# A change to a kernel

A Trainium2 kernel in raw Bass. Each change is traced through the code before it is run; then its result is given, and at the end why.

## The inputs

From the reference program:

~~~python
D_MODEL = 1024
BATCH = 1
SEQ = 512
DEPTH = 2
N_A = DEPTH // 2
N_B = DEPTH - N_A
DIFF_HEADS = 8
DIFF_HEAD_DIM = 64
DIFF_V_DIM = 2 * DIFF_HEAD_DIM
DIFF_QK_WIDTH = DIFF_HEADS * 2 * DIFF_HEAD_DIM
DIFF_V_WIDTH = DIFF_HEADS * DIFF_V_DIM
MLA_HEADS = 8
MLA_NOPE = 128
MLA_ROPE = 64
MLA_V = 128
Q_LORA = 384
KV_LORA = 256
D_FF = 4 * D_MODEL
ROPE_THETA = 10000.0
EPS = 1e-6
SUBLN_EPS = 1e-5
Q_BLOCK = 128
DEPTH_2 = 1
HEAD_DIM = 64
MIX_WIDTH = D_MODEL
GROUP_WIDTH = MIX_WIDTH // 4
CONV_WIDTH = 3
POOL_WINDOWS = (2, 4, 8, 16)
POOL_GROUP = GROUP_WIDTH // len(POOL_WINDOWS)
DSA_HEADS = GROUP_WIDTH // HEAD_DIM
IDX_HEADS = 8
IDX_DIM = 64
DSA_TOPK_MAX = 256
MOBA_HEADS = GROUP_WIDTH // HEAD_DIM
MOBA_BLOCK = 256
MOBA_TOPB_MAX = 3
REL_BUCKETS = 32
REL_MAX_DIST = 128
N_ATTN_HEADS = DSA_HEADS + MOBA_HEADS
D_FF_2 = -(-8 * D_MODEL // (3 * 256)) * 256
PLE_DIM = 256
MOBA_Q_BLOCK = 64
RMS_EPS = 1e-6
IN_COLS = sum(SPLIT_SIZES)
_drawn_inputs = setup_inputs
def setup_inputs(seed=0):
    out = dict(first_inputs(seed))
    for name, value in second_inputs(seed + 1).items():
        if name != "x":
            out[name + "_2"] = value
    return out
def setup_inputs(seed=0):
    import zlib
    import numpy as np
    out = dict(_drawn_inputs(seed))
    spreads = {}
    factors = {'lambda_q2': 8.0,
     'kv_in_norm_g': 7.063,
     'kv_norm_g': 7.062,
     'q_norm_g': 8.0,
     'pool_scale_2': 2.68,
     'g_ple_2': 23.573}
    for name, (base, spread) in spreads.items():
        noise = np.random.default_rng([zlib.crc32(name.encode()), seed]).standard_normal(out[name].shape)
        drawn = base * np.exp(spread * noise) if base else spread * noise
        out[name] = __import__('jax').numpy.asarray(drawn.astype(out[name].dtype))
    for name, factor in factors.items():
        out[name] = (out[name] * factor).astype(out[name].dtype)
    return out
~~~

## The kernel

This version passes the check below. Parts that the changes do not touch are left out, as marked.

~~~python
from contextlib import ExitStack
import numpy as np
import concourse.bass as bass
from concourse import mybir
F32 = mybir.dt.float32
F32R = mybir.dt.float32r
BF16 = mybir.dt.bfloat16
ALU = mybir.AluOpType
ACT = mybir.ActivationFunctionType
AX = mybir.AxisListType
P = 128
S = 512
QT = S // P
D = 1024
KD = D // P
CHUNK = 2048
HEADS = 8
# ... lines 18 to 27 left out
    at = 0
# ... lines 29 to 41 left out
C, T = {}, {}
# ... lines 43 to 45 left out
        C[name], T[name] = c, t
# ... lines 47 to 74 left out
GU_TILES = (8, 8, 6)
HID2 = 2 * 8 * ROUNDS
N_SILU = sum(GU_TILES)
# ... lines 78 to 84 stand in the diff
T_CK, T_CV, T_DQ, T_DK = (T["w_in2"] + j for j in (8, 18, 28, 30))
def _t_job(jb, i):
    pair, par = jb // 2, jb % 2
# ... lines 88 to 109 left out
def build(nc, wst, xT, gains, cos, sin, ident_in, mask_in, lam, pT_in, tab_in, buckets_in, pool_w_in, pool_fix_in, outT):
    ctx = ExitStack()
    with ctx:
        def sem(name):
            return ctx.enter_context(nc.semaphore(name))
        base = [(nc.sbuf_base + 31) // 32 * 32]
        top = nc.sbuf_usable_end
        def at(name, shape, dt, offset):
            return nc.alloc_sbuf_tensor_at(name, shape, dt, offset=offset)
# ... lines 119 to 125 left out
        raw = [sb(f"raw{s}", [P, CHUNK]) for s in range(2)]
        whi = [sb(f"whi{s}", [P, CHUNK], F32R) for s in range(2)]
# ... lines 128 to 132 left out
        xb_hi, xb_lo = xb[:, :, 0, :], xb[:, :, 1, :]
        cos_t, sin_t = sb("cos_t", [P, S]), sb("sin_t", [P, S])
        rstd_at = base[0]
        rstd_f = sb("rstd_f", [P, S])
# ... lines 137 to 158 left out
        G = base[0]
        K = 1024
        qk_raw = [at(f"qk_raw{j}", [P, 2, 2, S], F32, xb_at + (16 + 8 * j) * K) for j in range(2)]
        v_tok = at("v_tok", [P, QT, D], F32, G)
        stage = [at(f"stage{s}", [P, 2, S], F32, G + (16 + 4 * s) * K) for s in range(2)]
# ... lines 164 to 197 left out
        probs2 = [at(f"probs2{s}", [P, ROWLEN], F32, G + o * K) for s, o in enumerate((0, 5, 59, 10))]
        pT_pair = at("pT_pair", [P, 2 * ROWLEN // P, P], F32, xa_at + 6 * K)
        pool_w = at("pool_w", [P, 2, P], F32, xa_at + 31 * K)
        gate_t, silu_t, up_t, hid_t = (at(n, [P, 2, S], F32, G + 4 * K * j)
# ... lines 202 to 207 stand in the diff
        JOBS = [(dq2, dk2, dv, hd) for hd in range(4)] + [(cq2, ck2, cv, hd) for hd in range(4)]
        scratch = nc.dram_tensor("bias_scratch", (HEADS, P * ROWS), F32, kind="Internal").ap()
        rows_view = scratch.rearrange("h (p x) -> h p x", p=P)
# ... lines 211 to 238 left out
        ps = [ctx.enter_context(nc.psum_tensor(f"ps{b}", [P, S], F32)) for b in range(8)]
        STAT, BC, PT0, O_PS, OT = ps[6], ps[7], 4, ps[6], ps[7]
        MLA_O = PAIR_O = (ps[6], ps[7])
        PT = [ps[PT0 + b][:, col:col + P * (i + 1)] for i, (b, col) in enumerate(((0, 0), (1, 0), (0, P), (1, 0)))]
        raw_full = [sem(f"raw_full{s}") for s in range(2)]
        whi_done = sem("whi_done")
        wlo_done = sem("wlo_done")
        tile_done = sem("tile_done")
        bank_free = [sem(f"bank_free{b}") for b in range(4)]
        first_full = sem("first_full")
# ... lines 249 to 254 stand in the diff
        gain_loaded = sem("gain_loaded")
        buckets_loaded = sem("buckets_loaded")
        dve_const = sem("dve_const")
# ... lines 258 to 266 left out
        rstd_t_done = sem("rstd_t_done")
        bc_done = sem("bc_done")
        rstd_f_done = sem("rstd_f_done")
# ... lines 270 to 291 left out
        o_done = sem("o_done")
# ... lines 293 to 325 left out
        silu_done = sem("silu_done")
# ... lines 327 to 337 left out
        X = dict(qkv=0, diff_o=8, mlp0=16, dkv=24, dq=32, ckv=40, cq=42, mla_o=45, mlp1=53, w_in=61, mix=69, p=77, ffn=79, ple=87)
# ... lines 339 to 347 left out
        def _(sp):
# ... lines 349 to 370 left out
            sp.dma_start(raw[0][:, FIRST], wst[0][:, FIRST]).then_inc(first_full, 16)
            load_x(0)
            load_x(1)
            sp.dma_start(raw[0][:, SECOND], wst[0][:, SECOND]).then_inc(raw_full[0], 16)
# ... lines 375 to 401 left out
            for n in range(HEADS):
# ... lines 403 to 405 left out
                if n >= 2:
                    sp.wait_ge(tile_done, T["mla"] + 4 * (n - 1))
# ... lines 408 to 413 left out
                if n >= 2:
                    sp.wait_ge(o_done, HEADS + n - 1)
                sp.dma_start(mla_v[par][:, :, :], v_tok2[:, :, P * n:P * n + P]).then_inc(v_full[par], 16)
            load_pairs(C["wo_b"] + 2, C["mlp1"] + 1)
            sp.wait_ge(tile_done, T["wo_b"] + 1)
# ... lines 419 to 423 left out
            sp.wait_ge(tile_done, T["w_in"])
# ... lines 425 to 430 left out
            sp.wait_ge(tile_done, T["w_out"] + 1)
# ... lines 432 to 436 left out
            for j, half in enumerate(HALVES):
                sp.wait_ge(y_done, KD + j)
                sp.dma_start(out_view[:, KD - 1, half], h[:, KD - 1, half]).then_inc(out_done, 16)
            sp.wait_ge(out_done, 16 * (KD + 1))
        @block.tensor
        def _(pe):
            def products(out, lhs_hi, lhs_lo, rhs_hi, rhs_lo, first, last):
                pe.matmul(out, lhs_hi, rhs_hi, start=first, stop=False)
                pe.matmul(out, lhs_hi, rhs_lo, start=False, stop=False)
                return pe.matmul(out, lhs_lo, rhs_hi, start=False, stop=last)
            def bank_ready(t, per=0, i=0):
# ... lines 448 to 456 stand in the diff
                for a0 in range(0, n, 2):
                    pair = range(a0, min(a0 + 2, n))
# ... lines 459 to 474 stand in the diff
                                pe.matmul(out, w_lo[:, k, m], xhi[:, k, :], start=False, stop=False)
                                continue
                            mm = products(out, w_hi[:, k, m], w_lo[:, k, m], xhi[:, k, :], xlo[:, k, :],
                                          k == 0, k == kt - 1)
                            if k == kt - 1:
                                mm.then_inc(tile_done, 1)
                    for k in range(kt if late else 0):
                        pe.wait_ge(fresh[1], fresh[2] + k + 1)
                        for a in pair:
                            m = slice((a_from + a) * P, (a_from + a + 1) * P)
                            mm = pe.matmul(ps[(t0 + a) % 4][:, :], w_hi[:, k, m], xlo[:, k, :], start=False, stop=(k == kt - 1))
                            if k == kt - 1:
# ... lines 487 to 512 stand in the diff
                            mm = pe.matmul(out, w_hi[:, k, m], xlo[:, k, :], start=False, stop=(k == KD - 1))
                            if k == KD - 1:
                                mm.then_inc(tile_done, 1)
            def tokens(slot, c, t0, xhi, xlo, per=0, i=0, parts=(0, 1)):
                pe.wait_ge(wlo_done, c + 1)
                w_hi = whi[slot][:, :].rearrange("p (k m) -> p k m", k=KD)
                w_lo = wlo[slot][:, :].rearrange("p (k m) -> p k m", k=KD)
                for u in parts:
                    bank_ready(t0 + u, per, i)
                    for half in range(2):
# ... lines 523 to 527 left out
                    mm.then_inc(tile_done, 1)
            def stat(n):
                pe.wait_ge(ssq_done, SSQ[n + 1])
                for q in range(QT):
                    mm = pe.matmul(STAT[:, q:q + 1], ssq[:, q * P:(q + 1) * P], ones[:, :], start=True, stop=True)
                mm.then_inc(stat_done, 1)
            def broadcast(n, src=None):
                if src is None:
                    pe.wait_ge(rstd_t_done, n + 1)
                    src = rstd_t[:, 4 * n:4 * n + 4]
                for q in range(QT):
                    mm = pe.matmul(BC[:, q * P:(q + 1) * P], src[:, q:q + 1].to_broadcast([P, P]), ident[:, :],
                                   start=True, stop=True)
                mm.then_inc(bc_done, 1)
# ... lines 542 to 548 left out
            def linear(stage, pairs, xhi, xlo, fresh, norm=None, hook=None):
                c, t = C[stage], T[stage]
                features(c % 2, c, t, xhi, xlo, fresh=fresh, hook=hook)
                features((c + 1) % 2, c + 1, t + 2, xhi, xlo,
                         hook=(lambda k: late_rstd(norm, k)) if norm is not None else None)
# ... lines 554 to 560 left out
            def mlp(stage, norm, xhi, xlo, hhi, hlo, x0, hid0, rows=False):
                c, t = C[stage], T[stage]
                def one_round(r, first):
                    for u in range(4):
                        hook = None
                        if first and u == 1:
                            hook = lambda k: broadcast(norm) if k == 4 else None
                        elif first and u == 2 and rows:
                            bias_by_distance()
                        features((c + u) % 2, c + u + 8 * r, t + 2 * u, xhi, xlo, per=16, i=r, hook=hook,
                                 fresh=(xh_done, xl_done, x0) if first and u == 0 else None)
                        if first and u == 0:
                            stat(norm)
                    for d in range(4):
                        features((c + d) % 2, c + 4 + d + 8 * r, t + 8 + 2 * d, hhi, hlo, per=16, i=r,
                                 fresh=(hid_hi, hid_lo, hid0 + 8 * r) if d == 0 else None)
# ... lines 577 to 606 left out
            def qkv_part(c, u, halves):
                if u == 0 and 0 in halves:
                    pe.wait_ge(wlo_done, c + 1)
                w_hi, w_lo = (w[c % 2][:, :].rearrange("p (k m) -> p k m", k=KD) for w in (whi, wlo))
# ... lines 611 to 682 left out
            def out_part(u, ks):
                c, t = C["wo_a"] + u, T["wo_a"] + 2 * u
                w_hi, w_lo = (w[c % 2][:, :].rearrange("p (k m) -> p k m", k=KD) for w in (whi, wlo))
# ... lines 686 to 698 left out
            def out_last():
                k, t = KD - 1, T["wo_a"]
                pe.wait_ge(xh_done, X["diff_o"] + KD)
                for part in (0, 1):
                    if part:
                        pe.wait_ge(xl_done, X["diff_o"] + KD)
                    for u in range(2):
                        w_hi, w_lo = (w[(C["wo_a"] + u) % 2][:, :].rearrange("p (k m) -> p k m", k=KD)[:, k, :] for w in (whi, wlo))
# ... lines 707 to 757 left out
            features(c % 2, c, t, ckv_hi, ckv_lo, kt=2, cols=1024, n=8,
                     fresh=(xh_done, xl_done, X["ckv"]),
                     pair_hook=lambda a: broadcast(3) if a == 2 else None)
            pe.wait_ge(wlo_done, c + 2)
            stat(4)
            w_hi, w_lo = (w[(c + 1) % 2][:, :].rearrange("p (k m) -> p k m", k=2) for w in (whi, wlo))
            for q in range(QT):
                for half in range(2):
                    tt = t + 8 + 2 * q + half
                    bank_ready(tt)
                    for k in range(2):
                        rows, cols = slice(q * P, q * P + P), slice(512 * half, 512 * half + 512)
# ... lines 770 to 774 left out
            for u in range(3):
                features((c + u) % 2, c + u, t + 4 * u, cq_hi, cq_lo, kt=3, cols=512, n=4,
                         fresh=(xh_done, xl_done, X["cq"]) if u == 0 else None)
# ... lines 778 to 830 left out
            def final_rstd(k):
                if k == 4:
                    pe.wait_ge(rstd_f_done, 7)
# ... lines 834 to 841 left out
            def index_scores(i):
                for hd in range(IDX_HEADS):
# ... lines 844 to 850 left out
                    pe.matmul(ps[tt % 4][:, 0:P * (i + 1)], iq[rows, hd // 2, P * i:P * i + P],
                              (ik_iw, ik_odd)[hd % 2][rows, 0:P * (i + 1)], start=True, stop=True).then_inc(tile_done, 1)
            def scores2(pair, tiles):
                jobs = (2 * pair, 2 * pair + 1)
                for i in tiles:
# ... lines 856 to 860 left out
                    for jb in jobs:
# ... lines 862 to 866 left out
                        if not chosen:
                            mm.then_inc(tile_done, 1)
                for i in tiles:
                    if pair >= 2 and i >= 1:
                        pe.wait_ge(sel_done, i)
                        for jb in jobs:
                            pe.matmul(ps[T_JOB[jb][i] % 4][:, 0:P * (i + 1)], ident_b[:, :],
                                      sel[:, IDX_OFF[i]:IDX_OFF[i] + P * (i + 1)], start=False, stop=True)\
                                .then_inc(tile_done, 1)
            def weighted2(pair):
                if pair in (0, 2):
                    for tile in V_TILES[pair // 2]:
                        pe.wait_ge(bank_free[tile % 4], tile // 4 + 1)
                if pair >= 2:
                    pe.wait_ge(xl_done, X["mix"] + MIX_PAIR[pair - 2] + 1)
                pe.wait_ge(ptc_done, 4 * (2 * HEADS + 2 * pair + 2))
                for kt in range(QT):
                    for jb in (2 * pair, 2 * pair + 1):
                        _, _, v, hd = JOBS[jb]
                        half, first = slice(64 * (jb % 2), 64 * (jb % 2) + 64), pair_keys(jb, kt)
                        mm = pe.matmul(PAIR_O[pair % 2][half, P * kt:S], v[:, kt, 64 * hd:64 * hd + 64],
                                       pT_pair[:, first:first + QT - kt, :].rearrange("p k q -> p (k q)"), start=(kt == 0), stop=(kt == QT - 1))
                mm.then_inc(o_done, 1)
# ... lines 890 to 897 left out
            features((c + 1) % 2, c + 3, T_DK, xb_hi, xb_lo)
            scores2(0, (0, 1))
            tokens(c % 2, c + 4, T_DV[0], xb_hi, xb_lo, parts=(0,))
            scores2(0, (2, 3))
            tokens(c % 2, c + 4, T_DV[1] - 1, xb_hi, xb_lo, parts=(1,))
            for jb in range(8):
                ready = lambda j, i: (pn_done, 4 * (HEADS + jb) + j + 1)
                transposes(probs2[PROBS2[jb]], ready, 2 * HEADS + jb, (0, 1, 2), jb % 2)
                if jb < 6:
                    scores2(jb // 2 + 1, (2,) if jb % 2 else (0,))
# ... lines 908 to 915 stand in the diff
                    for a in range(2):
# ... lines 917 to 922 stand in the diff
                for a in range(2):
                    features(c % 2, c, t0 + a, xa_hi, xa_lo, kt=kt, n=1, a_from=a)
            c, t = C["w_out"], T["w_out"]
            features(c % 2, c, t, xa_hi, xa_lo, fresh=(xh_done, xl_done, X["mix"]))
            for u in (1, 2):
                features((c + u) % 2, c + u, t + 2 * u, xa_hi, xa_lo)
# ... lines 929 to 937 stand in the diff
            def gate_up(r, n, first):
# ... lines 939 to 945 stand in the diff
                c, t = C[f"dn{r}"], T[f"dn{r}"]
                for s in range(2):
                    features((c + s) % 2, c + s, t + 2 * s, xa_hi, xa_lo, kt=n,
                             fresh=(hid_hi, hid_lo, HID2 + 8 * r) if s == 0 else None)
                features(c % 2, c + 2, t + 4, xa_hi, xa_lo, kt=n)
                if r < len(GU_TILES) - 1:
                    features((c + 1) % 2, c + 3, t + 6, xa_hi, xa_lo, kt=n)
                else:
                    one_by_one(c + 3, t + 6, n)
            for r, n in enumerate(GU_TILES):
                gate_up(r, n, r == 0)
                down(r, n)
# ... lines 958 to 964 stand in the diff
            for j, half in enumerate(HALVES):
                bank_ready(t + 7 + j)
                for k in range(KD):
                    mm = products(ps[(t + 7 + j) % 4][:, 0:S // 2], w_hi[:, k, :], w_lo[:, k, :],
                                  xb_hi[:, k, half], xb_lo[:, k, half], k == 0, k == KD - 1)
                mm.then_inc(tile_done, 1)
        @block.scalar
        def _(act):
            def hi(c0, j, t_before):
                slot = c0 % 2
                act.wait_ge(raw_full[slot], 16 * (c0 // 2 + 1) + 8 * j)
                if not isinstance(t_before, int) or t_before > 0:
                    act.wait_ge(tile_done, t_before)
                act.activation(whi[slot][:, :], raw[slot][:, :], ACT.Copy).then_inc(whi_done, 1)
            def bank_out(t, per=0, i=0):
                act.wait_ge(bank_free[t % 4], t // 4 + 1 + (per // 4) * i)
            def x_hi(dst, src, scale):
                act.activation(dst, src, ACT.Copy, scale=scale).then_inc(xh_done, 1)
# ... lines 983 to 986 left out
            act.activation(whi[0][:, FIRST], raw[0][:, FIRST], ACT.Copy).then_inc(first_hi, 1)
            act.wait_ge(gain_loaded, 16)
            for k in range(KD):
                if k == 4:
                    act.wait_ge(raw_full[0], 16)
                    act.activation(whi[0][:, SECOND], raw[0][:, SECOND], ACT.Copy).then_inc(whi_done, 1)
# ... lines 993 to 1003 left out
            def take_v(c, u):
                b = CHUNK_BANKS[c] + u
                act.wait_ge(tile_done, 2 * c + u + 1)
# ... lines 1007 to 1013 left out
            act.wait_ge(rstd_t_done, 1)
# ... lines 1015 to 1028 left out
            def copy_pT(pT, par, n):
                for j, i in enumerate(TR_ORDER):
                    act.wait_ge(tr_done, 4 * n + TR_BANK[j])
                    if j == 0 and not (isinstance(n, int) and n < 2):
                        act.wait_ge(o_done, n - 1)
                    act.activation(pT[par][:, OFF[i]:OFF[i] + P * (i + 1)], PT[i],
                                   ACT.Copy).then_inc(ptc_done, 1)
            def diff_copy_o(par, n):
                act.wait_ge(o_done, n + 1)
                if not (isinstance(n, int) and n < 2):
                    act.wait_ge(ot_done, n - 1)
                act.activation(o_raw[par][:, :, :].rearrange("p a b -> p (a b)"), O_PS[:, :],
                               ACT.Copy).then_inc(oc_done, 1)
# ... lines 1042 to 1180 left out
            def mla_hi(par, n):
                act.wait_ge(o_done, HEADS + n + 1)
# ... lines 1183 to 1201 left out
            def index_relu(i):
                for hd in range(IDX_HEADS):
                    j, tt = IDX_HEADS * (i - 1) + hd, T_IDX[i] + hd
                    act.wait_ge(tile_done, tt + 1)
# ... lines 1206 to 1209 left out
            def take_tokens(dst, tiles, first=0):
                for u, tt in enumerate(tiles, first):
                    act.wait_ge(tile_done, tt + 1)
# ... lines 1213 to 1229 left out
            def copy_pT2(jb):
                n = 2 * HEADS + jb
                for j, i in enumerate(TR_ORDER):
                    act.wait_ge(tr_done, 4 * n + TR_BANK[j])
                    if j == 0 and jb >= 2:
                        act.wait_ge(o_done, 2 * HEADS + jb // 2)
                    act.activation(pT_pair[:, pair_rows(jb, i), :], PT[i].rearrange("p (k q) -> p k q", q=P),
                                   ACT.Copy).then_inc(ptc_done, 1)
            def normalise2(jb):
                act.wait_ge(ri_done, 2 * HEADS + jb + 1)
                for i in TR_ORDER:
                    row = probs2[PROBS2[jb]][:, OFF[i]:OFF[i] + P * (i + 1)]
                    act.activation(row, row, ACT.Copy, scale=rinv[:, jb % 2, i:i + 1]).then_inc(pn_done, 1)
            def pair_hi(pair):
                act.wait_ge(o_done, 2 * HEADS + pair + 1)
# ... lines 1245 to 1251 left out
            hi(c + 1, 0, T["w_in2"])
            index_relu(2)
            hi(c + 2, 0, T_CK + 2)
            take_tokens(cv, (T_CV, T_CV + 1))
            index_relu(3)
            hi(c + 3, 0, T_CV + 2)
            hi(c + 4, 0, T_DQ + 2)
            exp2(0, (0, 1))
# ... lines 1260 to 1280 stand in the diff
            conv_hi(0)
            pair_hi(3)
            conv_hi(1)
            def take_copy(dst, tt, square=None):
                act.wait_ge(tile_done, tt + 1)
                if square is not None:
                    act.activation(square, ps[tt % 4][:, :], ACT.Square).then_inc(sq_done, 1)
                act.activation(dst, ps[tt % 4][:, :], ACT.Copy).then_inc(bank_free[tt % 4], 1)
            c, t = C["w_out"], T["w_out"]
            for u in range(4):
                hi(c + u + 1, 0, t + 2 * u)
                if u == 2:
                    act.wait_ge(p_full, 16)
                    for a in range(2):
# ... lines 1295 to 1304 stand in the diff
                    act.wait_ge(done, len(order) * n0 + order.index(k) + 1)
# ... lines 1306 to 1324 stand in the diff
                    for s in range(2):
# ... lines 1326 to 1333 stand in the diff
                pair(0, first=(r == 0))
                with act.Fori(1, n // 2) as i:
                    pair(i)
            def down(r):
                c, t = C[f"dn{r}"], T[f"dn{r}"]
                for u in range(4):
                    hi(c + u + 1, 0, t + 2 * u)
                    for a in range(2):
                        if r == 0:
                            take_copy(branch[:, 2 * u + a, :], t + 2 * u + a)
                        elif r == len(GU_TILES) - 1:
                            bank_out(t + 2 * u + a)
                            act.activation(squares2[:, 2 * u + a, :], branch[:, 2 * u + a, :], ACT.Square).then_inc(sq_done, 1)
# ... lines 1347 to 1356 stand in the diff
                for a in range(2):
# ... lines 1358 to 1366 stand in the diff
                bank_out(t + KD - 1 + j)
                act.activation(silu_t[:, 1, half], gate_t[:, 1, half], ACT.Sigmoid).then_inc(silu_done, 1)
        @block.vector
        def _(dve):
            def lo(c, slot):
                dve.wait_ge(whi_done, c + 1)
                dve.tensor_tensor(wlo[slot][:, :], raw[slot][:, :], whi[slot][:, :].bitcast(F32),
                                  ALU.subtract).then_inc(wlo_done, 1)
# ... lines 1375 to 1378 left out
            def sum_squares(squares, n):
                dve.wait_ge(sq_done, SQ[n] + KD)
                dve.tensor_tensor(squares[:, 0:4, :], squares[:, 0:4, :], squares[:, 4:8, :], ALU.add).then_inc(ssq_done, 1)
                dve.wait_ge(ssq_done, SSQ[n] + 1)
# ... lines 1383 to 1401 stand in the diff
            dve.memset(ones[:, :], 1.0)
            dve.memset(half_neg[:, :], -0.5).then_inc(dve_const, 1)
            for part, done, made in ((FIRST, first_hi, first_lo), (SECOND, whi_done, wlo_done)):
                dve.wait_ge(done, 1)
                dve.tensor_tensor(wlo[0][:, part], raw[0][:, part], whi[0][:, part].bitcast(F32), ALU.subtract).then_inc(made, 1)
# ... lines 1407 to 1409 left out
            lo(1, 1)
            sum_squares(squares0, 0)
            dve.wait_ge(const_loaded, 16 * len(consts))
            for j in range(2):
                dve.tensor_tensor_reduce(out=lam_in[:, 2 * j, :], in0=lam_in[:, 2 * j, :],
                                         in1=lam_in[:, 2 * j + 1, :], scale=1.0, scalar=0.0, op0=ALU.mult,
                                         op1=ALU.add, accum_out=lam_ab[:, j:j + 1]).then_inc(lam_done, 1)
            dve.wait_ge(lam_exp, 1)
            dve.scalar_tensor_tensor(out=neg_lam[:, :], in0=lam_ab[:, 3:4], scalar=-LAMBDA_INIT, in1=lam_ab[:, 2:3],
                                     op0=ALU.add, op1=ALU.subtract).then_inc(dve_const, 1)
# ... lines 1420 to 1823 left out
            for jb in range(8):
# ... lines 1825 to 1839 left out
                if jb % 2 == 0 and jb:
                    if jb == 2:
                        dve.wait_ge(wlo_done, POOL_LO[1])
# ... lines 1843 to 1870 left out
            for a in range(2):
                x_lo(p_lo[:, a, :], p_raw[:, a, :], 1.0, p_hi[:, a, :], X["p"] + a)
            def onto_residual(n, gname, gnext, x0, n0, c_next):
                for k in (KD - 2, KD - 1):
                    dve.wait_ge(sq_done, SQ[n] + k + 1)
                    dve.wait_ge(ssq_done, SSQ[n] + k - 1)
                    dve.tensor_tensor(ssq[:, :], ssq[:, :], squares2[:, k, :], ALU.add).then_inc(ssq_done, 1)
                mean_square(n, D)
                dve.wait_ge(rstd_t_done, n + 1)
                lo_halves(c_next, (0,))
                dve.wait_ge(bc_done, n + 1)
# ... lines 1882 to 1896 stand in the diff
            dve.wait_ge(x2_done, 1)
            onto_residual(8, "mix_post", "ffn_pre", X["ffn"], 0, C["proj0"] + 1)
            def gate_up(r, n, first):
                c, t = C[f"gu{r}"], T[f"gu{r}"]
                def pair(i):
                    for s in range(2):
                        j = HID2 + 8 * r + 2 * i + s
                        if not (first and isinstance(i, int)):
# ... lines 1905 to 1915 stand in the diff
                        dve.tensor_tensor(gate_t[:, s, :], ps[tt % 4][:, :], rstd_f[:, :], ALU.mult)\
                            .then_inc(bank_free[tt % 4], 1)
                        tile_ready(tt + 1, 4, i)
                        dve.tensor_tensor(up_t[:, s, :], ps[(tt + 1) % 4][:, :], rstd_f[:, :], ALU.mult)\
                            .then_inc(bank_free[(tt + 1) % 4], 1)
                pair(0)
                with dve.Fori(1, n // 2) as i:
                    pair(i)
            def down(r):
                c, t = C[f"dn{r}"], T[f"dn{r}"]
                for u in range(4):
                    lo(c + u + 1, (c + u + 1) % 2)
                    for a in range(2):
# ... lines 1929 to 1935 left out
                        dve.tensor_tensor(branch[:, k, :], ps[tt % 4][:, :], branch[:, k, :], ALU.add)\
                            .then_inc(bank_free[tt % 4], 1)
            for r, n in enumerate(GU_TILES):
                gate_up(r, n, r == 0)
                down(r)
            onto_residual(10, "ffn_post", "ple", X["ple"], 1, C["proj1"] + 1)
            c, t = C["ple"], T["ple"]
            def add_gated(k):
# ... lines 1944 to 1964 stand in the diff
                        add_gated(2 * u - 2 + a)
            k = KD - 2
            dve.wait_ge(silu_done, N_SILU + k + 1)
# ... lines 1968 to 1971 left out
            for j, half in enumerate(HALVES):
# ... lines 1973 to 1976 left out
                dve.wait_ge(silu_done, N_SILU + k + j + 1)
# ... lines 1978 to 1980 left out
                dve.tensor_tensor(h[:, k, half], h[:, k, half], projected[:, k, half], ALU.add).then_inc(y_done, 1)
        @block.gpsimd
        def _(pool):
            def square_tile(src, k, n):
                if k == 0:
                    pool.tensor_tensor(ssq[:, :], src, src, ALU.mult).then_inc(sq_done, 1)
                else:
# ... lines 1988 to 1991 left out
                    pool.tensor_tensor(ssq[:, :], ssq[:, :], sq_tmp[:, :], ALU.add).then_inc(ssq_done, 1)
            def rstd(n):
                pool.wait_ge(ms_done, n + 1)
                pool.tensor_tensor(rstd_t[:, 4 * n:4 * n + 4], ms_t[:, 4 * n:4 * n + 4], half_neg[:, :], ALU.pow).then_inc(rstd_t_done, 1)
            def add_squares(squares, n, last=KD):
                for k in range(1, last):
# ... lines 1998 to 2000 left out
                    pool.tensor_tensor(ssq[:, :], squares[:, 0, :] if k == 1 else ssq[:, :], squares[:, k, :],
                                       ALU.add).then_inc(ssq_done, 1)
# ... lines 2003 to 2005 left out
            def rope(t, dst1, dst2, rope_tmp, per=0, i=0):
                b = (t + 1) % 4
                pool.wait_ge(bank_free[b], (t + 1) // 4 + 1 + (per // 4) * i)
                pool.tensor_tensor(dst1, dst1, rope_tmp[:, 0, :], ALU.subtract)
                pool.tensor_tensor(dst2, dst2, rope_tmp[:, 1, :], ALU.add).then_inc(rope_done, 1)
            def rope_add(c):
# ... lines 2012 to 2014 left out
                pool.tensor_tensor(raw_qk[:, 1, s, :], raw_qk[:, 1, s, :], rope_odd[:, :], ALU.add).then_inc(rope_done, 1)
# ... lines 2016 to 2140 left out
def pack_weights(inp):
    chunks = []
    def put(w, cols, k_tiles=KD):
# ... lines 2144 to 2155 left out
    for j in range(4):
        for part in range(2):
            cols = [part * D + 64 * (4 * j + comp) + 32 * half + r
# ... lines 2159 to 2169 left out
    for part in range(2):
# ... lines 2171 to 2173 left out
    for part in range(2):
# ... lines 2175 to 2178 left out
    at = dict(a_in=0, a_c=256, a_b=512, pv=768, cq=1024, ck=1280, cv=1536, iq=1792, ik=2304, iw=2368, dq=2376, dk=2632, dv=2888)
# ... lines 2180 to 2185 left out
    for tiles, first in ((MIX_CONV, 0), (MIX_POOL, 2), (MIX_PAIR[2:], 4), (MIX_PAIR[:2], 6)):
        order[list(tiles)] = first, first + 1
    put_all(wo[order].reshape(D, D))
    proj, gate_up, down = inp["w_ple_proj_2"][0], inp["w_gate_up_2"][0], inp["w_down_2"][0]
# ... lines 2190 to 2252 left out
~~~

## The check

Each version is built for the chip and then run in the instruction-level simulator with its race detector on. The run must end, and the outputs must be finite and agree with the reference within bounds. A version can fail by a data race, a semaphore race, a deadlock, NaN or inf, wrong values, a read of memory that it has not written, or a refusal by the build. The simulator fills memory that was never written with NaN and refuses most reads of bytes that still belong to an earlier tile.

## Change 1, to the kernel above

~~~diff
--- before.py
+++ after.py
@@ -78,7 +78,8 @@
 WARM = 18
 FIRST, SECOND = slice(0, KD // 2 * 256), slice(KD // 2 * 256, KD * 256)
 HALVES = (slice(0, S // 2), slice(S // 2, S))
-RES_DVE, RES_POOL = (0, 2, 4, 7), (1, 3, 5, 6)
+RES_DVE, RES_POOL = (0, 3, 5, 7), (1, 2, 4, 6)
+AHEAD = {1: (0, 1), 3: (2,), 4: (3,)}
 POOL_GROUPS = ((0, slice(0, 64), 0, 2), (0, slice(64, 128), 1, 4), (1, slice(0, 64), 2, 8), (1, slice(64, 128), 3, 16))
 POOL_STEPS = (2, 2, 6, 6)
 T_IDX = [None] + [T["w_in2"] + 10 * j for j in range(3)]
@@ -202,6 +203,7 @@
                                        for j, n in enumerate(("gate_t", "silu_t", "up_t", "hid_t")))
         squares2 = at("squares2", [P, KD, S], F32, G)
         p_raw = at("p_raw", [P, 2, S], F32, G + 20 * K)
+        raw_tiles = at("raw_tiles", [P, 2, S], F32, G + 20 * K)
         p_hi, p_lo = (at(n, [P, 2, S], F32R, G + (24 + 4 * j) * K) for j, n in enumerate(("p_hi", "p_lo")))
         branch = at("branch", [P, KD, S], F32, G + 32 * K)
         projected = at("projected", [P, KD, S], F32, G + 48 * K)
@@ -249,6 +251,8 @@
         first_hi = sem("first_hi")
         first_lo = sem("first_lo")
         half_lo = sem("half_lo")
+        half_hi = sem("half_hi")
+        raw_scaled = sem("raw_scaled")
         zeros_done = sem("zeros_done")
         x_loaded = [sem(f"x_loaded{i}") for i in range(4)]
         const_loaded = sem("const_loaded")
@@ -448,9 +452,11 @@
                 if not isinstance(i, int) or t // 4 + (per // 4) * i > 0:
                     pe.wait_ge(bank_free[t % 4], t // 4 + (per // 4) * i)
             def features(slot, c, t0, xhi, xlo, kt=KD, cols=256, n=2, a_from=0, per=0, i=0, fresh=None,
-                         hook=None, pair_hook=None):
+                         hook=None, pair_hook=None, half=None):
                 if isinstance(c, int) and c == 0:
                     pe.wait_ge(first_lo, 1)
+                elif half is not None:
+                    pe.wait_ge(half_lo, half)
                 else:
                     pe.wait_ge(wlo_done, c + 1)
                 w_hi, w_lo = (w[slot][:, 0:kt * cols].rearrange("p (k m) -> p k m", k=kt) for w in (whi, wlo))
@@ -459,16 +465,18 @@
                     late = fresh is not None and a0 == 0
                     if pair_hook is not None:
                         pair_hook(a0)
-                    for a in pair:
-                        bank_ready(t0 + a, per, i)
                     for k in range(kt):
                         if isinstance(c, int) and c == 0 and k == KD // 2:
                             pe.wait_ge(wlo_done, 1)
+                        if half is not None and k == KD // 2:
+                            pe.wait_ge(wlo_done, c + 1)
                         if hook is not None:
                             hook(k)
                         if late:
                             pe.wait_ge(fresh[0], fresh[2] + k + 1)
                         for a in pair:
+                            if k == 0:
+                                bank_ready(t0 + a, per, i)
                             out, m = ps[(t0 + a) % 4][:, :], slice((a_from + a) * P, (a_from + a + 1) * P)
                             if late:
                                 pe.matmul(out, w_hi[:, k, m], xhi[:, k, :], start=(k == 0), stop=False)
@@ -487,26 +495,40 @@
                                 mm.then_inc(tile_done, 1)
             def features_two(c, t0, xhi, xlo, fresh, norm, n0):
                 parts = [[w[(c + j) % 2][:, :].rearrange("p (k m) -> p k m", k=KD) for w in (whi, wlo)] for j in range(2)]
-                for j, (w_hi, w_lo) in enumerate(parts):
-                    pe.wait_ge(half_lo, 2 * n0 + j + 1)
+                def by_high(j, k, part, start=False):
                     for a in range(2):
-                        bank_ready(t0 + 2 * j + a)
-                    for k in range(KD):
-                        if k == KD // 2:
-                            pe.wait_ge(wlo_done, c + j + 1)
-                        if j == 0:
-                            pe.wait_ge(fresh[0], fresh[2] + k + 1)
-                        for a in range(2):
-                            out, m = ps[(t0 + 2 * j + a) % 4][:, :], slice(a * P, (a + 1) * P)
-                            pe.matmul(out, w_hi[:, k, m], xhi[:, k, :], start=(k == 0), stop=False)
-                            pe.matmul(out, w_lo[:, k, m], xhi[:, k, :], start=False, stop=False)
+                        pe.matmul(ps[(t0 + 2 * j + a) % 4][:, :], parts[j][part][:, k, a * P:(a + 1) * P], xhi[:, k, :],
+                                  start=start, stop=False)
+                pe.wait_ge(half_lo, 3 * n0 + 1)
+                for a in range(2):
+                    bank_ready(t0 + a)
+                for k in range(KD):
+                    if k == KD // 2:
+                        pe.wait_ge(wlo_done, c + 1)
+                    pe.wait_ge(fresh[0], fresh[2] + k + 1)
+                    by_high(0, k, 0, k == 0)
+                    by_high(0, k, 1)
+                    for later in AHEAD.get(k, ()):
+                        if later == 0:
+                            pe.wait_ge(half_hi, 2 * n0 + 1)
+                            for a in range(2):
+                                bank_ready(t0 + 2 + a)
+                        by_high(1, later, 0, later == 0)
+                pe.wait_ge(whi_done, c + 2)
+                for k in range(KD // 2, KD):
+                    by_high(1, k, 0)
+                pe.wait_ge(half_lo, 3 * n0 + 2)
+                for k in range(KD):
+                    if k == KD // 2:
+                        pe.wait_ge(wlo_done, c + 2)
+                    by_high(1, k, 1)
                 for j, (w_hi, _) in enumerate(parts):
                     for k in range(KD):
                         if j == 0:
-                            if k == KD - 2:
-                                stat(norm)
                             pe.wait_ge(fresh[1], fresh[2] + k + 1)
-                        elif k == 2:
+                        elif k == 3:
+                            stat(norm)
+                        elif k == 6:
                             broadcast(norm)
                         for a in range(2):
                             out, m = ps[(t0 + 2 * j + a) % 4][:, :], slice(a * P, (a + 1) * P)
@@ -908,8 +930,6 @@
                 transposes(probs2[PROBS2[jb]], ready, 2 * HEADS + jb, (3,), jb % 2)
                 if jb < 6:
                     scores2(jb // 2 + 1, (3,) if jb % 2 else (1,))
-                if jb % 2:
-                    weighted2(jb // 2)
                 if jb == 7:
                     pe.wait_ge(pool_d_done, 4)
                     pe.wait_ge(poolw_full, 16)
@@ -917,6 +937,8 @@
                         bank_ready(T_POOL + a)
                         pe.matmul(ps[(T_POOL + a) % 4][:, :], pool_w[:, a, :], pool_d[:, a, :], start=True, stop=True)\
                             .then_inc(tile_done, 1)
+                if jb % 2:
+                    weighted2(jb // 2)
                 u = C["att2"] + jb // 2
                 features(u % 2, u, T_PROJ[jb], xb_hi, xb_lo, n=1, a_from=jb % 2)
             def one_by_one(c, t0, kt):
@@ -929,9 +951,14 @@
             one_by_one(c + 3, t + 6, KD)
             def proj(u):
                 c, t = C[f"proj{u}"], T[f"proj{u}"]
-                features(c % 2, c, t, p_hi, p_lo, kt=2, cols=512, hook=lambda k: stat(8 + 2 * u) if k == 1 else None)
-                features(c % 2, c, t + 2, p_hi, p_lo, kt=2, cols=512, a_from=2,
-                         hook=lambda k: broadcast(8 + 2 * u) if k == 0 else None)
+                features(c % 2, c, t, p_hi, p_lo, kt=2, cols=512,
+                         hook=lambda k: stat(8 + 2 * u) if k == 1 and u == 0 else None)
+                for a in range(2):
+                    if a == u:
+                        broadcast(8 + 2 * u)
+                    elif a < u:
+                        stat(8 + 2 * u)
+                    features(c % 2, c, t + 2 + a, p_hi, p_lo, kt=2, cols=512, n=1, a_from=2 + a)
             for k in range(2):
                 pe.wait_ge(xl_done, X["p"] + k + 1)
             proj(0)
@@ -939,7 +966,9 @@
                 c, t = C[f"gu{r}"], T[f"gu{r}"]
                 if first:
                     features_two(c, t, xb_hi, xb_lo, (xh_done, xl_done, X["ffn"]), 9, 0)
-                with pe.Fori(1 if first else 0, n // 2) as i:
+                    for s in range(2):
+                        features((c + s) % 2, c + s + 2, t + 4 + 2 * s, xb_hi, xb_lo, half=None if s else 3)
+                with pe.Fori(2 if first else 0, n // 2) as i:
                     for s in range(2):
                         features((c + s) % 2, c + s + 2 * i, t + 2 * s, xb_hi, xb_lo, per=4, i=i)
             def down(r, n):
@@ -958,7 +987,7 @@
             proj(1)
             c, t = C["ple"], T["ple"]
             features_two(c, t, xb_hi, xb_lo, (xh_done, xl_done, X["ple"]), 11, 1)
-            features(c % 2, c + 2, t + 4, xb_hi, xb_lo)
+            features(c % 2, c + 2, t + 4, xb_hi, xb_lo, half=6)
             slot = (c + 3) % 2
             features(slot, c + 3, t + 6, xb_hi, xb_lo, n=1)
             w_hi, w_lo = (w[slot][:, :].rearrange("p (k m) -> p k m", k=KD)[:, :, P:2 * P] for w in (whi, wlo))
@@ -1260,21 +1289,20 @@
             hi(c + 5, 0, T_DK + 2)
             take_tokens(dv, T_DV[0:1])
             exp2(0, (2, 3))
+            normalise2(0)
             take_tokens(dv, T_DV[1:2], 1)
-            for jb in range(2):
-                normalise2(jb)
             c = C["att2"]
             for jb in range(8):
                 copy_pT2(jb)
                 if jb < 6:
                     exp2(jb // 2 + 1, (2, 3) if jb % 2 else (0, 1))
-                    if jb % 2:
-                        normalise2(jb + 1)
-                        normalise2(jb + 2)
+                if jb < 7:
+                    normalise2(jb + 1)
                 if jb >= 2 and jb % 2 == 0:
                     pair_hi((jb - 2) // 2)
                 if jb % 2 == 0:
                     hi(c + jb // 2 + 1, 0, T_PROJ[jb - 1] + 1 if jb else T_DV[1] + 1)
+            act.wait_ge(o_done, 2 * HEADS + 4)
             for a in range(2):
                 act.wait_ge(tile_done, T_POOL + a + 1)
                 x_hi(xa_hi[:, MIX_POOL[a], :], ps[(T_POOL + a) % 4][:, :], g("pool_scale", a))
@@ -1295,10 +1323,14 @@
                         x_hi(p_hi[:, a, :], p_raw[:, a, :], 1.0)
                 for a in range(2):
                     take_copy(branch[:, 2 * u + a, :], t + 2 * u + a, square=squares2[:, 2 * u + a, :])
-            def proj(u):
-                hi(C[f"proj{u}"] + 1, 0, T[f"proj{u}"])
-                for a in range(4):
+            def proj(u, tiles):
+                for a in tiles:
                     take_copy(projected[:, 4 * u + a, :], T[f"proj{u}"] + a)
+            def half_high(c, half, t_before):
+                act.wait_ge(raw_full[c % 2], 16 * (c // 2 + 1))
+                act.wait_ge(tile_done, t_before)
+                part, made = ((FIRST, half_hi), (SECOND, whi_done))[half]
+                act.activation(whi[c % 2][:, part], raw[c % 2][:, part], ACT.Copy).then_inc(made, 1)
             def onto_residual(gname, n0, stage):
                 def part(k):
                     done, order = (res_dve, RES_DVE) if k in RES_DVE else (res_pool, RES_POOL)
@@ -1306,19 +1338,28 @@
                     x_hi(xb_hi[:, k, :], h[:, k, :], g(gname, k))
                 def square(k):
                     act.activation(squares2[:, k, :], h[:, k, :], ACT.Square).then_inc(sq_done, 1)
-                c = C[stage] + 1
-                for k in range(KD):
+                second_hi = lambda half: half_high(C[stage] + 1, half, T[stage])
+                hi(C[f"proj{n0}"] + 1, 0, T[f"proj{n0}"])
+                proj(n0, (0, 1, 2))
+                part(0)
+                proj(n0, (3,))
+                part(1)
+                second_hi(0)
+                for k in range(2, 6):
                     part(k)
-                    if k == 0:
-                        act.wait_ge(raw_full[c % 2], 16 * (c // 2 + 1))
-                        act.wait_ge(tile_done, T[stage])
-                        act.activation(whi[c % 2][:, FIRST], raw[c % 2][:, FIRST], ACT.Copy)
-                    elif k == 2:
-                        act.activation(whi[c % 2][:, SECOND], raw[c % 2][:, SECOND], ACT.Copy).then_inc(whi_done, 1)
+                second_hi(1)
+                for k in range(6, KD):
+                    part(k)
                 for k in range(KD):
                     square(k)
-            proj(0)
             onto_residual("ffn_pre", 0, "gu0")
+            def take_raw(t0):
+                for a in range(2):
+                    act.wait_ge(tile_done, t0 + a + 1)
+                    act.activation(raw_tiles[:, a, :], ps[(t0 + a) % 4][:, :], ACT.Copy).then_inc(bank_free[(t0 + a) % 4], 1)
+            def take_rstd(n):
+                act.wait_ge(bc_done, n + 1)
+                act.activation(rstd_f[:, :], BC[:, :], ACT.Copy).then_inc(rstd_f_done, 1)
             def gate_up(r, n):
                 c, t = C[f"gu{r}"], T[f"gu{r}"]
                 def pair(i, first=False):
@@ -1326,8 +1367,14 @@
                         if not first:
                             hi(c + s + 1, 2 * i, t + 2 * s + 4 * i)
                         if first and s == 0:
-                            hi(c + 2, 0, t + 2)
-                        act.wait_ge(bank_free[(t + 2 * s) % 4], (t + 2 * s) // 4 + 1 + i)
+                            half_high(c + 2, 0, t + 2)
+                            take_raw(t)
+                            half_high(c + 2, 1, t + 2)
+                            take_rstd(9)
+                        if first and s == 0:
+                            act.wait_ge(raw_scaled, 2)
+                        else:
+                            act.wait_ge(bank_free[(t + 2 * s) % 4], (t + 2 * s) // 4 + 1 + i)
                         act.activation(silu_t[:, s, :], gate_t[:, s, :], ACT.Silu).then_inc(silu_done, 1)
                         act.wait_ge(hid_sq, HID2 + 8 * r + 2 * i + s + 1)
                         act.activation(xa_hi[:, 2 * i + s, :], hid_t[:, s, :], ACT.Copy).then_inc(hid_hi, 1)
@@ -1347,10 +1394,12 @@
             for r, n in enumerate(GU_TILES):
                 gate_up(r, n)
                 down(r)
-            proj(1)
             onto_residual("ple", 1, "ple")
             c, t = C["ple"], T["ple"]
-            hi(c + 2, 0, t + 2)
+            half_high(c + 2, 0, t + 2)
+            take_raw(t)
+            half_high(c + 2, 1, t + 2)
+            take_rstd(11)
             for u in range(4):
                 if u == 1:
                     hi(c + 3, 0, t + 4)
@@ -1358,9 +1407,11 @@
                     k = 2 * u + a
                     if k == KD - 1:
                         break
-                    bank_out(t + k)
                     if u:
+                        bank_out(t + k)
                         act.wait_ge(gated_done, k - 1)
+                    else:
+                        act.wait_ge(raw_scaled, 2 + k + 1)
                     act.activation(silu_t[:, a, :], gate_t[:, a, :], ACT.Sigmoid).then_inc(silu_done, 1)
             act.wait_ge(gated_done, KD - 2)
             for j, half in enumerate(HALVES):
@@ -1383,19 +1434,25 @@
                 dve.tensor_tensor(squares[:, 0:2, :], squares[:, 0:2, :], squares[:, 2:4, :], ALU.add).then_inc(ssq_done, 1)
                 dve.wait_ge(ssq_done, SSQ[n] + 2)
                 dve.tensor_tensor(ssq[:, :], squares[:, 0, :], squares[:, 1, :], ALU.add).then_inc(ssq_done, 1)
-            def lo_halves(c, halves=(0, 1)):
-                dve.wait_ge(whi_done, c + 1)
+            def lo_halves(c, halves=(0, 1), first_hi_part=None):
+                if first_hi_part is None:
+                    dve.wait_ge(whi_done, c + 1)
+                else:
+                    dve.wait_ge(half_hi, first_hi_part)
                 for half in halves:
                     part, made = ((FIRST, half_lo), (SECOND, wlo_done))[half]
                     dve.tensor_tensor(wlo[c % 2][:, part], raw[c % 2][:, part], whi[c % 2][:, part].bitcast(F32),
                                       ALU.subtract).then_inc(made, 1)
+            def scale_raw(tile, a, tt):
+                dve.wait_ge(bank_free[tt % 4], tt // 4 + 1)
+                dve.tensor_tensor(tile, raw_tiles[:, a, :], BC[:, :], ALU.mult).then_inc(raw_scaled, 1)
             def mean_square(n, dim):
                 dve.wait_ge(stat_done, STATS[n] + 1)
                 dve.tensor_scalar(ms_t[:, 4 * n:4 * n + 4], STAT[:, 0:QT], 1.0 / dim, EPS, ALU.mult, ALU.add).then_inc(ms_done, 1)
             def take_rstd(n, dst=None):
                 dve.wait_ge(bc_done, n + 1)
                 dve.tensor_copy((rstd_f if dst is None else dst)[:, :], BC[:, :]).then_inc(rstd_f_done, 1)
-                dve.wait_ge(rstd_f_done, n + 1 - (n > 8) - (n > 10))
+                dve.wait_ge(rstd_f_done, n + 1)
             def tile_ready(t, per=0, i=0):
                 dve.wait_ge(tile_done, t + 1 + per * i)
             dve.memset(zeros[:, :], 0.0).then_inc(zeros_done, 1)
@@ -1882,15 +1939,21 @@
                 def add(k):
                     dve.wait_ge(branch_done, KD * n0 + k + 1)
                     dve.tensor_tensor(h[:, k, :], h[:, k, :], branch[:, k, :], ALU.add).then_inc(res_dve, 1)
-                for k in range(KD):
+                def scaled(k):
                     dve.scalar_tensor_tensor(out=branch[:, k, :], in0=branch[:, k, :], scalar=g(gname, k),
                                              in1=BC[:, :], op0=ALU.mult, op1=ALU.mult).then_inc(branch_done, 1)
-                    if k in (0, 2, 7):
-                        add(k)
-                    elif k == 3:
-                        lo_halves(c_next, (1,))
-                    elif k == 5:
-                        add(4)
+                scaled(0)
+                scaled(1)
+                add(0)
+                for k in (2, 3, 4):
+                    scaled(k)
+                add(3)
+                scaled(5)
+                lo_halves(c_next, (1,))
+                scaled(6)
+                add(5)
+                scaled(7)
+                add(7)
                 lo_halves(c_next + 1)
                 for k in range(KD):
                     x_lo(xb_lo[:, k, :], h[:, k, :], g(gnext, k), xb_hi[:, k, :], x0 + k)
@@ -1905,11 +1968,17 @@
                             lo(c + s + 1 + 2 * i, (c + s + 1) % 2)
                         if first and isinstance(i, int) and s == 0:
                             sum_squares(squares2, 9)
+                            lo_halves(c + 2, (0,), 2)
                             mean_square(9, D)
-                            dve.wait_ge(rstd_t_done, 9 + 1)
-                            lo(c + 2, c % 2)
-                            take_rstd(9)
+                            dve.wait_ge(bc_done, 9 + 1)
+                        elif first and isinstance(i, int):
+                            dve.wait_ge(rstd_f_done, 9)
                         tt = t + 2 * s
+                        if first and isinstance(i, int) and s == 0:
+                            scale_raw(gate_t[:, 0, :], 0, tt)
+                            scale_raw(up_t[:, 0, :], 1, tt + 1)
+                            lo_halves(c + 2, (1,))
+                            continue
                         tile_ready(tt, 4, i)
                         if not (first and isinstance(i, int)):
                             dve.wait_ge(hid_sq, j - 1)
@@ -1944,21 +2013,26 @@
                 dve.wait_ge(gated_done, k + 1)
                 dve.tensor_tensor(h[:, k, :], h[:, k, :], projected[:, k, :], ALU.add).then_inc(y_done, 1)
             sum_squares(squares2, 11)
+            lo_halves(c + 2, (0,), 4)
             mean_square(11, D)
-            dve.wait_ge(rstd_t_done, 11 + 1)
-            lo(c + 2, c % 2)
-            take_rstd(11)
+            dve.wait_ge(bc_done, 11 + 1)
             for u in range(4):
+                if u == 1:
+                    dve.wait_ge(rstd_f_done, 10)
                 for a in range(2):
                     k, tt = 2 * u + a, t + 2 * u + a
                     if k == KD - 1:
                         break
+                    if u == 0:
+                        scale_raw(gate_t[:, a, :], a, tt)
+                        continue
                     tile_ready(tt)
-                    if u:
-                        dve.wait_ge(silu_done, N_SILU + k - 1)
+                    dve.wait_ge(silu_done, N_SILU + k - 1)
                     dve.tensor_tensor(gate_t[:, a, :], ps[tt % 4][:, :], rstd_f[:, :], ALU.mult)\
                         .then_inc(bank_free[tt % 4], 1)
-                if u == 1:
+                if u == 0:
+                    lo_halves(c + 2, (1,))
+                elif u == 1:
                     lo(c + 3, (c + 3) % 2)
                 if u:
                     for a in range(2):
~~~

### Trace

1. The diff in order.
- Constants: RES_DVE and RES_POOL are permuted; AHEAD is new.
- Buffers: raw_tiles is added at G+20K, [P,2,S], over p_raw.
- Semaphores: half_hi and raw_scaled are added.
- PE features: a half= wait is added, and bank_ready moves to k==0.
- PE features_two: rewritten, with chunk c+1's high products run ahead.
- PE attention: the pool matmul moves before weighted2(3).
- PE proj: stat and broadcast move.
- PE gate_up: chunks c+2 and c+3 are unrolled. The ple call gets half=6.
- ACT: normalise2 is spread out, and an o_done wait comes before MIX_POOL. proj, half_high, part, take_raw and take_rstd change.
- DVE: lo_halves, scale_raw, residual order, gate_up and ple change.

2. Bytes of raw_tiles. It spans G+20K to G+24K. squares2 covers G to G+16K, gate_t/silu_t/up_t/hid_t end at G+16K, p_hi starts at G+24K and branch at G+32K. Could ACT overwrite p_raw before DVE has read it for p_lo? PE runs `pe.wait_ge(xl_done, X["p"] + k + 1)` before proj(0), and take_raw waits a later gu0 tile_done. Closed. For ple, the old scale_raw reads precede raw_scaled 2, on which ACT waited.

3. half_lo counts. n0=0: c gives 1, c+1 gives 2, and `lo_halves(c + 2, (0,), 2)` gives 3. PE waits 3*0+1, 3*0+2 and half=3. n0=1: 4, 5, 6; PE waits 4, 5, 6. half_hi: second_hi(0) gives 1 and half_high(c+2,0) gives 2, then 3 and 4. PE waits 1 and 3; DVE waits 2 and 4. All agree.

4. whi_done and wlo_done. FIRST increments half_hi or half_lo, and SECOND increments whi_done or wlo_done. So chunk c+1 brings whi_done to c+2, which is what PE waits for. Chunk c+2 brings wlo_done to c+3, which features(c+2) waits for at k=4. One increment per chunk remains.

5. features_two, j=1. AHEAD at k=1 issues later=0 with start and later=1; k=3 issues 2, and k=4 issues 3. These use columns 0..1023 of whi, exactly FIRST. xhi tile `later` never exceeds k, which has been waited for. k=4..7 follow whi_done c+2. Each of the 8 k's gets one high product, one low product and one closing product. Four tiles lie in four banks, so no start clears another group. Values hold.

6. Does that order deadlock? PE at k=1 needs half_hi 1 and proj tiles 2 and 3 freed. ACT takes tiles 0,1,2, runs part(0), takes tile 3, runs part(1), then second_hi(0), which waits only for proj tiles. part(0) needs res_dve 1, from add(0) after bc_done. Broadcast(8) is issued before proj tile 2. For u=1, stat(10) precedes tile 2 and broadcast(10) precedes tile 3; neither needs ACT's proj copies. No cycle.

7. Residual counts. DVE adds 0, 3, 5, 7; branch_done is k+1 or more before each. ACT waits `len(order) * n0 + order.index(k) + 1`: 1, 2, 3, 4 for the DVE tiles. The gpsimd loop is left out; ACT's index follows RES_POOL. add(7) precedes lo_halves(c_next+1), and second_hi(1) follows part(5), so neither engine waits on the other's later work.

8. gu0, pair 0. half_high(c+2,0,t+2) waits for tiles t and t+1, finished at the end of j=0, before stat(9) at j=1, k=3. DVE does sum_squares, the half low, then mean_square(9), which waits for that stat. The broadcast at k=6 waits for rstd_t from gpsimd. No cycle. whi[c%2] is overwritten only after j=0's last products. wlo[c%2] was read before those, and DVE follows through half_hi.

9. up_t. bank_free of tile t+1 now fires in ACT's take_raw, before DVE writes up_t. Can the consumer read it early? The consumer's line is left out, but the product also needs silu_t. ACT issues that Silu only after `act.wait_ge(raw_scaled, 2)`, so both scale_raw writes are complete. A silu_done wait orders it.

10. gate_t[:,0] and up_t overlap squares2 tiles 0,1 and 4,5. DVE waits bc_done 10 before writing, and that follows stat, which needs the finished ssq. Closed.

11. raw_scaled in ple: DVE raises it to 3 and 4; ACT waits 2+k+1 = 3 and 4. rstd_f_done: norms 0..7 give 8, ACT's take_rstd(9) gives 9, and take_rstd(11) gives 10; DVE waits 9 and 10 before reading rstd_f. Old rstd_f readers in gate_up precede broadcast(11) through the residual chain.

12. BC is ps[7]. After bc_done 10, DVE's scale_raw and ACT's `act.activation(rstd_f[:, :], BC[:, :], ACT.Copy)` may both read it, with nothing ordering them. The Trainium skill's PSUM page says that ScalarE and VectorE reads of one bank and quadrant at once raise PSUM_COLLISION and return wrong data on hardware. For byte ordering there is no writer: the next broadcast comes after both reads. Whether the check counts a read against a read as a bank conflict is not shown. This stays an open risk in both gu0 and ple.

13. PE loop. The unrolled calls use c+2/t+4 and c+3/t+6, what i=1 gave; Fori(2,4) continues with i=2,3. bank_ready at k==0 still precedes each tile's start matmul.

14. Pool matmul before weighted2(3). tile_done order is unchanged, since weighted2 increments only o_done. T_POOL no longer implies that weighted2(3) has read pT_pair (xa_at+6K to 16K). ACT adds `act.wait_ge(o_done, 2 * HEADS + 4)` before writing xa_hi, exactly pair 3's count. copy_pT2(7) is already issued, so no cycle. The pool_d producer is left out.

15. normalise2. Jobs 0..7 still run once each in order. copy_pT2(1) follows normalise2(1), run at jb=0. Slot rinv[jb%2] of job 5 needs exp2(2,(2,3)) at jb=3, after normalise2(3) at jb=2. Now exp2(2,(0,1)) precedes the ri_done wait of job 3. If the exp sums share two slots, a write could pass DVE's read. The bodies of exp2 and the DVE loop are left out, so this cannot be settled.

16. New operands: scale_raw has one PSUM input, SBUF output and fp32; ACT copies read PSUM or SBUF. All legal. Added space lies over existing bytes.

17. Weighing: every printed count, wait and overlap closes. The risks are step 12's unordered reads of bank 7, and then the hidden sums in step 15. The riskiest new access with a closing line is up_t, closed by `act.wait_ge(raw_scaled, 2)`. The forecast is a pass, with a bank conflict as the main alternative.

Verdict before the run: it passes the check (chance of passing: 66 in 100).

### Result

The version failed with a data race.

~~~text
PsumBankConflict: PSUM bank conflict (core 0): DVE READ(ps7) and the earlier Activation READ(ps7) both use PSUM bank 7, partitions 0-31, and nothing orders them: the earlier instruction is Activation instruction #654 and engine DVE is only synchronized with Activation instructions through #651.
Prior Instruction I-9133 : ACT Activation wait:S[bc_done]>=10 out=[dt.float32@rstd_f_61_set:[[512, 128], [1, 512]]] in=[dt.float32@ps7_set:[[512, 128], [1, 512]], 0, 1, 0] func=ActivationFunctionType.Copy  update:S[rstd_f_done]++1
Current Instruction I-11364 : DVE TensorTensor wait:S[bank_free2]>=83 out=[dt.float32@gate_t_144_set:[[1024, 128], [1, 512]]] in=[dt.float32@raw_tiles_150_set:[[1024, 128], [1, 512]], dt.float32@ps7_set:[[512, 128], [1, 512]]] op=AluOpType.mult  update:S[raw_scaled]++1
~~~

## Trying a fix

Step 12 found this fault. Prior instruction I-9133 (Activation #654) is `take_rstd(9)` copying `BC`, which is ps7; I-11364 is a DVE `scale_raw` product reading the same bank, with DVE synchronized only through #651. The copy in `take_rstd(11)` has the same gap.

~~~diff
--- before.py
+++ after.py
@@ -1359,4 +1359,5 @@
                     act.activation(raw_tiles[:, a, :], ps[(t0 + a) % 4][:, :], ACT.Copy).then_inc(bank_free[(t0 + a) % 4], 1)
             def take_rstd(n):
+                act.wait_ge(raw_scaled, n - 7)
                 act.wait_ge(bc_done, n + 1)
                 act.activation(rstd_f[:, :], BC[:, :], ACT.Copy).then_inc(rstd_f_done, 1)
~~~

`n - 7` gives 2 for norm 9 and 4 for norm 11, so each copy follows both `scale_raw` reads. Those need only `bc_done` and the earlier `take_raw`; DVE waits for `rstd_f_done` 9 or 10 afterwards, so no cycle forms. No count or buffer changes. The remaining risk is a later fault, likely in the ple stage or left-out lines, that this stop concealed. Chance of passing: 80 in 100.

The patched version passed the check.

The pass confirms the patch in both stages, in the simulator; it was not run on a chip. It cures the fault, and the check reported no other conflict. It gives up the overlap of ACT's copy with DVE's two products. DVE also passes `half_hi` and `stat_done` waits before its products, but ACT raises that `half_hi` count before its `take_raw`, and `stat_done` comes before `bc_done`, so the forecast's two conditions cover them. The message names only the gu0 pair; the same gap in ple follows from the code.

## Why change 1 failed

The deciding rule comes from the skill's PSUM page and the check: two engines may not use one bank and quadrant at once, reads included. Before the change DVE alone took these two broadcasts, through its own `take_rstd`, so no second engine read them. On a chip, overlapping reads, possible because one `bc_done` increment can release both engines, raise PSUM_COLLISION and mostly return wrong data.

The trace in hindsight. Step 12 had the exact pair in both places and cited the page, then left it open: "Whether the check counts a read against a read as a bank conflict is not shown." The page's rule covers reads against reads and asks for ordering by bank and quadrant. With `bc_done` as the common release and no wait between the readers, the forecast should have been a failure by data race. "For byte ordering there is no writer" was beside the point, because the rule concerns bank access.

Step 17's "every printed count, wait and overlap closes" is false, because step 12 had left two pairs of reads unordered. Step 6's "which waits only for proj tiles" omits the `raw_full` wait in `half_high`. Step 10 names two `squares2` tiles for `gate_t[:,0]`, which covers only tile 0. Step 7 gives only the first call's ACT waits, 1 to 4; for n0=1 the formula gives 5 to 8. Step 11's counts stand, but they cover rstd_f and do not protect BC. The doubt in step 15 about the exp sums is not what stopped the run, and the patched version passed with that order unchanged.

To carry over. When a change makes two of TensorE, ScalarE and VectorE use one PSUM bank in the same quadrant, look for a wait, or a chain of waits, that orders the two accesses; without one they can collide, even when both only read and whichever bytes of the bank they touch.
